# A change to a kernel

A Trainium2 kernel in Tile. Each change is traced through the code before it is run; then its result is given, and at the end why.

## The inputs

From the reference program:

~~~python
D_MODEL = 1024
BATCH = 1
SEQ = 1024
DEPTH = 1
DEC_BATCH = 1
DEC_SEQ = 64
PAST_LEN = 256
CHUNK = 64
Q_BLOCK = 128
HEAD_DIM = 64
FOX_HEADS = 4
DIFF_HEADS = 4
DIFF_DK = 32
DIFF_DV = 64
SB_HEADS = 4
GDN_HEADS = 4
GDN_DK = 64
GDN_DV = 64
CONV_WIDTH = 4
GDN_CHUNK = CHUNK
N_BRANCH = 4
BRANCH_W = 256
D_FF = -(-(8 * D_MODEL) // (3 * 256)) * 256
EPS = 1e-6
GDN_CONV_CH = GDN_HEADS * (2 * GDN_DK + GDN_DV)
FOX_COLS = 3 * FOX_HEADS * HEAD_DIM + FOX_HEADS
DIFF_COLS = 2 * DIFF_HEADS * 2 * DIFF_DK + DIFF_HEADS * DIFF_DV
SB_COLS = 3 * SB_HEADS * HEAD_DIM
GDN_COLS = GDN_CONV_CH + 2 * GDN_HEADS + GDN_HEADS * GDN_DV
GATE_COLS = N_BRANCH * D_MODEL
N_IN = FOX_COLS + DIFF_COLS + SB_COLS + GDN_COLS + GATE_COLS
SPLITS = (FOX_COLS, FOX_COLS + DIFF_COLS, FOX_COLS + DIFF_COLS + SB_COLS, FOX_COLS + DIFF_COLS + SB_COLS + GDN_COLS)
F32 = jnp.float32
kernel_name = 'hybrid_streaming_encoder_step'
_first_inputs = setup_inputs
_narrow_inputs = setup_inputs
~~~

The reference program's inputs, by name, type and shape:

~~~text
x_prompt: float32 [1, 1024, 1024]
x_sample: float32 [1, 64, 1024]
cache_fox_k: float32 [1, 1, 256, 4, 64]
cache_fox_v: float32 [1, 1, 256, 4, 64]
cache_fox_logf: float32 [1, 1, 256, 4]
cache_diff_k: float32 [1, 1, 256, 4, 64]
cache_diff_v: float32 [1, 1, 256, 4, 64]
cache_sb_k: float32 [1, 1, 256, 4, 64]
cache_sb_v: float32 [1, 1, 256, 4, 64]
state_gdn: float32 [1, 1, 4, 64, 64]
state_gdn_conv: float32 [1, 1, 3, 768]
norm1_g: float32 [1, 1024]
w_in: float32 [1, 1024, 7436]
b_fox_f: float32 [1, 4]
diff_lq1: float32 [1, 32]
diff_lk1: float32 [1, 32]
diff_lq2: float32 [1, 32]
diff_lk2: float32 [1, 32]
diff_subln_g: float32 [1, 64]
gdn_conv_w: float32 [1, 4, 768]
gdn_a_log: float32 [1, 4]
gdn_dt_bias: float32 [1, 4]
gdn_norm_g: float32 [1, 64]
w_branch: float32 [1, 4, 256, 1024]
w_out: float32 [1, 1024, 1024]
norm2_g: float32 [1, 1024]
w_ffn_gate: float32 [1, 1024, 2816]
w_ffn_up: float32 [1, 1024, 2816]
w_ffn_down: float32 [1, 2816, 1024]
final_norm_g: float32 [1024]
~~~

## The kernel

This version passes the check below. Parts that the changes do not touch are left out, as marked.

~~~python
import math
from contextlib import ExitStack
import concourse.bass as bass
import concourse.tile as tile
from concourse import mybir
from concourse.masks import make_identity
from concourse._compat import with_exitstack
F16 = mybir.dt.float16
BF16 = mybir.dt.bfloat16
F32 = mybir.dt.float32
AF = mybir.ActivationFunctionType
ALU = mybir.AluOpType
AX = mybir.AxisListType
PSUM = bass.MemoryType.PSUM
P = 128
D = 1024
KD = D // P
SEQ, SMP, PAST = 1024, 64, 256
T = SEQ + SMP
NT = 9
NH = 4
BW = 256
# ... lines 23 to 25 left out
OFF_FOX, OFF_DIFF, OFF_SB, OFF_GDN, OFF_GATE = 0, 772, 1540, 2308, 3340
OFF_ABZ = OFF_GDN + 768
PIECES = [(0, 364), (364, 364), (728, 360)]
WS = 32.0
IWS = 1.0 / WS
PS = 1024.0
IPS = 1.0 / PS
BIG = 1e30
LAM_INIT = 0.8 - 0.6 * math.exp(0.0)
HT = T // 2
GROUPS = (2, 4, 4, 4, 4, 4)
# ... lines 37 to 43 stand in the diff
def tile_hybrid_encoder(ctx, tc, i, o):
    nc = tc.nc
    act, vec, gps, pe, sync = nc.scalar, nc.vector, nc.gpsimd, nc.tensor, nc.sync
    def acopy(out, in_, scale=1.0):
        return act.activation(out, in_, AF.Copy, scale=scale)
    def stt(out, in0, s, in1, op0, op1):
        return vec.scalar_tensor_tensor(out=out, in0=in0, scalar=s, in1=in1, op0=op0, op1=op1)
    def tt(out, in0, in1, op, eng=None):
        return (eng or vec).tensor_tensor(out=out, in0=in0, in1=in1, op=op)
# ... lines 53 to 59 left out
    gs_ = ExitStack()
    gs = gs_.enter_context(tc.tile_pool(name="gs", bufs=1, side="right"))
    up = ctx.enter_context(tc.tile_pool(name="u", bufs=1))
    wp = ctx.enter_context(tc.tile_pool(name="w", bufs=2, reuse_waits="tile"))
    pp_ = ExitStack()
    pp = pp_.enter_context(tc.tile_pool(name="ps", bufs=1, space=PSUM))
    def pd(name="pd"):
        return pp.tile([P, 512], F32, tag="d", name=name, bufs=2)
# ... lines 68 to 81 left out
    def afsel(t, cols, cm, base, op, fill):
        gps.affine_select(out=t, in_=t, compare_op=op, fill=fill, base=base, pattern=cols, channel_multiplier=cm)
# ... lines 84 to 92 left out
    def load_unit(parts, n, kk=8):
        with tc.high_priority():
            return load_unit_(parts, n, kk, wt("wh"), wt("wl"))
# ... lines 96 to 98 left out
    def wt(tag):
# ... lines 100 to 104 left out
        return pool.tile([P, 8 * BW], F16, tag=tag, name=tag, bufs=2 if pool is wp else 1)
    def load_unit_(parts, n, kk, wh, wl, w32t=None):
        wh, wl = (a.rearrange("p (k c) -> p k c", k=8) for a in (wh, wl))
        for k0 in range(0, kk, 4):
            kn = min(4, kk - k0)
            w32 = w32t() if w32t else wp.tile([P, 4, BW], F32, tag="w32", name="w32", bufs=3)
            c = 0
            for src, r0, c0, w in parts:
                with tc.issue_after(ahead[0]) if ahead else ExitStack():
# ... lines 114 to 118 left out
            acopy(wh[:, k0:k0 + kn, :n], w32[:, :kn, :n], WS)
            stt(wl[:, k0:k0 + kn, :n], w32[:, :kn, :n], WS, wh[:, k0:k0 + kn, :n], ALU.mult, ALU.subtract)
        return wh, wl
    def gemm_b(ps, n, xh, xl, tok, wu, N, ks=None):
        wh, wl = wu
        K = wh.shape[1] if ks is None else ks
# ... lines 125 to 130 left out
    def gemm_2(ps, n, xh, xl, tok, wa, wb, N):
        for k in range(KD):
            for x, q in ((xh, 0), (xh, 1), (xl, 0)):
                for h, w in enumerate((wa, wb)):
                    pe.matmul(ps[h * n:h * n + n, :N], lhsT=x[:, k, tok:tok + n], rhs=w[q][:, k, :N],
                              start=(k == 0 and x is xh and q == 0), stop=(k == KD - 1 and x is xl))
    def gemm_a(ps, wu, m0, xh, xl, off, n, K):
        wh, wl = wu
        for k in range(K):
            a = wh[:, k, m0:m0 + P]
            b = wl[:, k, m0:m0 + P]
            pe.matmul(ps[:, :n], lhsT=a, rhs=xh[:, k, off:off + n], start=(k == 0), stop=False)
            pe.matmul(ps[:, :n], lhsT=a, rhs=xl[:, k, off:off + n], start=False, stop=False)
            mm = pe.matmul(ps[:, :n], lhsT=b, rhs=xh[:, k, off:off + n], start=False, stop=(k == K - 1))
        return mm
    def rms_to(pool, xt, n, g_bc, outh, outl, tok):
        u32 = pool.tile([P, D], F32, tag="nu", name="u32", bufs=2)
# ... lines 148 to 150 left out
        ts(rs[:n], ss[:n], 1.0 / D, EPS, ALU.mult, ALU.add, eng=gps)
        tt(rs[:n], rs[:n], mh[:n], ALU.pow, eng=gps)
        stt(u32[:n], xt[:n], rs[:n], g_bc[:n], ALU.mult, ALU.mult)
        for q in range(2):
# ... lines 155 to 159 left out
            acopy(hi, pv)
            tt(lo, pv, hi, ALU.subtract)
# ... lines 162 to 165 left out
    w_in = i["w_in"][0]
    pj_ = ExitStack()
    sp_ = ExitStack()
    wa_ = ExitStack()
    sp = sp_.enter_context(tc.tile_pool(name="sp", bufs=1, side="right", reuse_waits="tile"))
    pj = pj_.enter_context(tc.tile_pool(name="pj", bufs=1, side="right", reuse_waits="tile"))
    wa = wa_.enter_context(tc.tile_pool(name="wa", bufs=1, side="right", reuse_waits="tile"))
    u1 = up.tile([P, 2, KD, T], F16, tag="u", name="u1")
    uh, ul = u1[:, 0], u1[:, 1]
    with tc.tile_pool(name="n1", bufs=1, reuse_waits="tile") as n1:
        g1 = n1.tile([P, D], F32, name="g1")
        xts = []
        with tc.high_priority():
            for t in range(NT):
                xt = n1.tile([P, D], F32, tag="xt", name="xt", bufs=6)
                early = sync.dma_start(xt[:rows(t)], xrows(t))
                xts.append(xt)
                if t == 0:
                    sync.dma_start(g1, i["norm1_g"][0].partition_broadcast(P))
                    wua = load_unit_([(w_in, 0, OFF_ABZ, 264), (w_in, 0, OFF_FOX + 768, 4)], 268, 8,
                                     *(wa.tile([P, 8 * 268], F16, name="wa" + q) for q in "hl"),
                                     lambda: wa.tile([P, 4, 268], F32, tag="wa32", name="wa32", bufs=2))
        for t in range(NT):
            rms_to(n1, xts[t], rows(t), g1, uh, ul, t * P)
    zd = tc.dram_tile([T, BW], F32, name="zd")
    ckd = tc.dram_tile([NH, SEQ + PAST + SMP], F32, name="ckd")
    qd = {b: tc.dram_tile([T, 1024], F16, name="qd_" + b) for b in ("sb", "fox", "diff")}
    KW = SEQ + PAST + SMP
    kd_ = {b: tc.dram_tile([KW, 1024 if b == "diff" else 512], F16, name="kd_" + b) for b in ("sb", "fox", "diff")}
    vd = {b: tc.dram_tile([KW, 512], F16, name="vd_" + b) for b in ("sb", "fox", "diff")}
    od = {b: tc.dram_tile([2, P, 2, T], F16, name="od_" + b) for b in ("sb", "fox")}
    gtd = {b: tc.dram_tile([D, T], F32, name="gtd_" + b) for b in ("sb", "fox", "diff", "gdn")}
    for b in ("diff", "gdn"):
        od[b] = tc.dram_tile([T, 512], F16, name="od_" + b)
# ... lines 200 to 213 left out
    wu = wua
# ... lines 215 to 254 left out
    cmp_ = cm_.enter_context(tc.tile_pool(name="cm", bufs=1, side="right", reuse_waits="tile"))
# ... lines 256 to 271 left out
    gps.dma_start(ckd, cS)
    cm_.close()
# ... lines 274 to 277 left out
    def put_k(b, src, s, n, row, r0=0):
        r = slice(r0, r0 + n)
        if b == "diff":
            ks = pj.tile([P, 8, 4, 32], F16, tag="ks", name="ks", bufs=4)
            s8 = src.rearrange("p (a e) -> p a e", e=32)
            acopy(ks[r, :, 0:2, :], bc(s8[:, :, None, :], [n, 8, 2, 32]), s)
            for q in range(2):
                stt(ks[r, :, 2 + q, :], s8, s, ks[r, :, q, :], ALU.mult, ALU.subtract)
        else:
            ks = pj.tile([P, NH, 2, 64], F16, tag="ks", name="ks", bufs=4)
            s4 = src.rearrange("p (h e) -> p h e", h=NH)
            acopy(ks[r, :, 0, :], s4, s)
            stt(ks[r, :, 1, :], s4, s, ks[r, :, 0, :], ALU.mult, ALU.subtract)
        sync.dma_start(kd_[b][row:row + n], ks[r].rearrange("p h l e -> p (h l e)"))
    def put_v(b, src, s, n, row, r0=0):
        r = slice(r0, r0 + n)
        vs = pj.tile([P, NH, 2, 64], F16, tag="vs", name="vs", bufs=4)
        s4 = src.rearrange("p (h e) -> p h e", h=NH)
        acopy(vs[r, :, 0, :], s4, s)
        stt(vs[r, :, 1, :], s4, s, vs[r, :, 0, :], ALU.mult, ALU.subtract)
        sync.dma_start(vd[b][row:row + n], vs[r].rearrange("p h l e -> p (h l e)"))
    def put_q(b, src, n, t):
        s = -IWS if b == "fox" else IWS
        if b == "diff":
            qs = pj.tile([P, 8, 2, 2, 32], F16, tag="qs", name="qs", bufs=5)
            pv = src.rearrange("p (a e) -> p a e", e=32)
            acopy(qs[:n, :, :, 0, :], bc(pv[:, :, None, :], [n, 8, 2, 32]), s)
            for q in range(2):
                stt(qs[:n, :, q, 1, :], pv, s, qs[:n, :, q, 0, :], ALU.mult, ALU.subtract)
        else:
            qs = pj.tile([P, NH, 2, 2, 64], F16, tag="qs", name="qs", bufs=5)
            pv = src.rearrange("p (a e) -> p a e", e=64)
            acopy(qs[:n, :, 0, :, :], bc(pv[:, :, None, :], [n, NH, 2, 64]), s)
            for q in range(2):
                stt(qs[:n, :, 1, q, :], pv, s, qs[:n, :, 0, q, :], ALU.mult, ALU.subtract)
# ... lines 313 to 315 left out
    def proj_bank():
        nproj[0] += 1
        if not wide[0]:
            return pd()
        return (psc if nproj[0] % 2 else pd)()
    def project(b):
        off = br_off[b]
        wq = load_unit([(w_in, 0, off, BW)], BW)
        for t in range(8):
            ps = proj_bank()
            gemm_b(ps, P, uh, ul, t * P, wq, BW)
            with tc.high_priority():
                put_q(b, ps[:, :BW], P, t)
            yield 2.6
        for which, name in zip((1, 2), br_out[b]):
            wu = load_unit([(w_in, 0, off + which * BW, BW)], BW)
            put = put_k if which == 1 else put_v
            for j in range(2):
                c32 = pj.tile([P, BW], F32, tag="ev32", name="c32", bufs=4)
                sync.dma_start(c32, i["cache_" + name][0, 0, j * P:(j + 1) * P].rearrange("p h e -> p (h e)"))
                put(b, c32, 1.0, P, SEQ + j * P)
            for t in (8, 0, 1, 2, 3, 4, 5, 6, 7):
# ... lines 338 to 340 left out
                if t == 8 and which == 1:
                    r0 = SMP
                    gemm_2(ps, n, uh, ul, t * P, wq, wu, BW)
                else:
                    gemm_b(ps, n, uh, ul, t * P, wu, BW)
                r = slice(r0, r0 + n)
                with tc.high_priority():
                    if r0:
                        put_q(b, ps[:n, :BW], n, t)
                    e32 = pj.tile([P, BW], F32, tag="ev32", name="e32", bufs=4)
                    acopy(e32[r], ps[r, :BW], IWS)
# ... lines 352 to 357 left out
                yield 2.6
# ... lines 359 to 362 left out
    def chunks(W):
        return [(c, min(512, W - c)) for c in range(0, W, 512)]
    def p_tiles(W, n):
        nb = (W + P - 1) // P
        st = at.tile([P, 2, 1024], F16, tag="st", name="st", bufs=3)
        sv = st.rearrange("p a b -> p (a b)")[:, :2 * nb * P].rearrange("p (a b) -> p a b", a=2)
        if W % P:
            vec.memset(sv[:n, :, W:], 0.0)
        pt = at.tile([P, 16, P], F16, tag="pt", name="pt", bufs=4)
        def transpose():
            sync.dma_start_transpose(out=pt[:, 0:2 * nb, 0:n], in_=sv[:n].rearrange("p a b -> p (a b)"))
            return lambda hl, j, ks: pt[:ks, hl * nb + j, 0:n]
        return sv, transpose
# ... lines 376 to 383 left out
    def pv_pair(b, pair, t, n, vt, vl, pts):
        ps = pso("pv")
        nb = len(vl)
        for j, (vi, ks) in enumerate(vl):
            for q, (vh, ph) in enumerate(((0, 0), (1, 0), (0, 1))):
# ... lines 389 to 392 left out
        acopy(os_[:, 0, :n], ps[:, :n], IPS)
        stt(os_[:, 1, :n], ps[:, :n], IPS, os_[:, 0, :n], ALU.mult, ALU.subtract)
        gps.dma_start(od[b][pair, :, :, t * P:t * P + n], os_[:, :, :n])
    def load_kv(b, pair):
# ... lines 397 to 404 left out
        cs = slice(pair * 256, (pair + 1) * 256)
# ... lines 406 to 409 left out
        qt = at.tile([P, 4, P], F16, tag="qt", name="qt", bufs=3)
        sync.dma_start_transpose(out=qt[:, :, 0:n], in_=qd[b][t * P:t * P + n, pair * 512:(pair + 1) * 512])
        return qt
    dense, side = [], []
    debt = [0.0]
    def drain(gens, last=None):
        while gens if last is None else last in gens:
            for _ in gens[0]:
                pass
            gens.pop(0)
    def fill(us):
        debt[0] += us
        debt[0] = min(debt[0], us + 4.0)
        while dense and debt[0] > 0:
            c = next(dense[0], None)
            if c is None:
                dense.pop(0)
            else:
# ... lines 428 to 434 stand in the diff
            for t in QORD:
                n, kc, W, vl = qgeom(t)
                qt = load_q("sb", pair, t, n)
                pts = []
                for hp in range(2):
                    z = at.tile([P, 1024], F32, tag="wk", name="z", bufs=6)
                    e = at.tile([P, 1024], F32, tag="wk", name="e", bufs=6)
                    cu = at.tile([P, 1024], F32, tag="wk", name="cu", bufs=6)
                    for c0, w in chunks(W):
                        ps = psc()
                        diag = W - n - c0 if c0 + w == W else None
                        scores(ps, n, w, qt[:, 2 * hp, :n], qt[:, 2 * hp + 1, :n], kT[hp], kc + c0,
                               mk_sb if diag is not None else None, diag)
                        acopy(z[:n, c0:c0 + w], ps[:n, :w], 0.125)
                    act.activation(e[:n, :W], z[:n, :W], AF.Abs)
                    act.activation(e[:n, :W], e[:n, :W], AF.Exp, scale=-1.0)
                    act.activation(e[:n, :W], e[:n, :W], AF.Ln, bias=1.0)
                    ts(cu[:n, :W], z[:n, :W], 0.0, None, ALU.max)
                    r = cu[:n, :W][:, ::-1]
                    vec.tensor_tensor_scan(out=r, data0=r, data1=e[:n, :W][:, ::-1], initial=0.0,
                                           op0=ALU.add, op1=ALU.add)
                    tt(z[:n, :W], z[:n, :W], cu[:n, :W], ALU.subtract)
# ... lines 457 to 463 stand in the diff
    def attend_fox():
        for pair in range(2):
            kT, vt = load_kv("fox", pair)
            ckb = cb.tile([P, 2, KW], F32, tag="ckb", name="ckb", bufs=1)
            for hp in range(2):
                gps.dma_start(ckb[:, hp], ckd[2 * pair + hp].partition_broadcast(P))
            for t in QORD:
                n, kc, W, vl = qgeom(t)
                qt = load_q("fox", pair, t, n)
                pts = []
                for hp in range(2):
                    s = at.tile([P, 1024], F32, tag="wk", name="s", bufs=6)
                    mn = at.tile([P, 4], F32, tag="sm", name="mn", bufs=6)
                    for c, (c0, w) in enumerate(chunks(W)):
                        ps = psc()
                        diag = W - n - c0 if c0 + w == W else None
                        scores(ps, n, w, qt[:, 2 * hp, :n], qt[:, 2 * hp + 1, :n], kT[hp], kc + c0,
                               mk_fox if diag is not None else None, diag)
                        vec.tensor_tensor_reduce(
                            out=s[:n, c0:c0 + w], in0=ps[:n, :w], in1=ckb[:n, hp, kc + c0:kc + c0 + w], scale=0.125,
                            scalar=(3e38 if c == 0 else mn[:n, c - 1:c]), op0=ALU.add, op1=ALU.min,
                            accum_out=mn[:n, c:c + 1])
                    act.activation(s[:n, :W], s[:n, :W], AF.Exp, scale=-1.0, bias=mn[:n, c:c + 1], accum_out=mn[:n, 2:3])
                    vec.reciprocal(mn[:n, 3:4], mn[:n, 2:3])
# ... lines 488 to 494 stand in the diff
    lq = gs.tile([P, 4, 32], F32, name="lq")
    for j, nme in enumerate(("diff_lq1", "diff_lq2", "diff_lk1", "diff_lk2")):
        with tc.issue_after(early.ins):
            sync.dma_start(lq[:, j], i[nme][0].partition_broadcast(P))
    tt(lq[:, 0:2], lq[:, 0:2], lq[:, 2:4], ALU.mult)
    lam = gs.tile([P, 2], F32, name="lam")
    vec.tensor_reduce(out=lam, in_=lq[:, 0:2], op=ALU.add, axis=AX.X)
    act.activation(lam, lam, AF.Exp)
    nlam = gs.tile([P, 1], F32, name="nlam")
    stt(nlam, lam[:, 1:2], -LAM_INIT, lam[:, 0:1], ALU.add, ALU.subtract)
    gsub = gs.tile([P, 64], F32, name="gsub")
    with tc.issue_after(early.ins):
# ... lines 507 to 509 left out
    def diff_out(pair, t, n, nb, vl, vt, hp, pt, o32):
        po = pso("po")
        for j, (vi, ks) in enumerate(vl):
# ... lines 513 to 516 left out
        t32 = at.tile([P, 64], F32, tag="t64", name="t32", bufs=2)
        acopy(t32[:n], po[:n, 64:P], IPS)
        stt(o32[:n, hp], po[:n, 0:64], IPS, t32[:n], ALU.mult, ALU.add)
# ... lines 520 to 524 left out
        vec.tensor_reduce(out=ss[:n, 0:2], in_=sq[:n], op=ALU.add, axis=AX.X)
        ts(ss[:n, 0:2], ss[:n, 0:2], 1.0 / 64, EPS, ALU.mult, ALU.add, eng=gps)
        tt(ss[:n, 0:2], ss[:n, 0:2], mhb[:n, 0:2], ALU.pow, eng=gps)
# ... lines 528 to 530 left out
        acopy(os_[:n, 0], o32[:n])
        tt(os_[:n, 1], o32[:n], os_[:n, 0], ALU.subtract)
        gps.dma_start(od["diff"][t * P:t * P + n].rearrange("p (l r c) -> p l r c", l=2, r=2)[:, :, pair],
                          os_[:n].rearrange("p l h e -> p l (h e)"))
    def attend_diff():
        for pair in range(2):
            kT, vt = load_kv("diff", pair)
            for t in QORD:
                n, kc, W, vl = qgeom(t)
# ... lines 540 to 542 left out
                for hp in range(2):
                    sm = at.tile([P, 16], F32, tag="sm16", name="sm16", bufs=4)
                    pr = []
                    ch = chunks(W)
                    for c in range(2):
                        p = at.tile([P, 1024], F32, tag="wk", name="p", bufs=6)
                        pss = []
                        for cc, (c0, w) in enumerate(ch):
                            ps = psc()
                            m = mk_diff if (t < 8 and c0 + w == W) else None
                            scores(ps, n, w, qt[:, 2 * hp + c, :n], None, kT[2 * hp + c], kc + c0, m, W - n - c0)
                            vec.tensor_reduce(out=sm[:n, 2 * c + cc:2 * c + cc + 1], in_=ps[:n, :w], op=ALU.max, axis=AX.X)
                            pss.append(ps)
# ... lines 556 to 561 left out
                        for cc, (c0, w) in enumerate(ch):
# ... lines 563 to 569 left out
                        pr.append((p, sm[:n, l:l + 1]))
# ... lines 571 to 573 left out
                    stt(cf, cf, l1, nlam[:n], ALU.mult, ALU.mult)
                    vec.reciprocal(r1, l1)
                    ts(r1, r1, PS, None, ALU.mult)
                    stt(p1[:n, :W], p2[:n, :W], cf, p1[:n, :W], ALU.mult, ALU.add)
                    sv, tr = p_tiles(W, n)
                    acopy(sv[:n, 0, :W], p1[:n, :W], r1)
                    stt(sv[:n, 1, :W], p1[:n, :W], r1, sv[:n, 0, :W], ALU.mult, ALU.subtract)
                    pt = tr()
                    fill(FILL_DIFF * W / 2)
                    diff_out(pair, t, n, nb, vl, vt, hp, pt, o32)
    XG = 3 + SEQ + 3 + SMP
    def gdn_project(xg):
        for u2 in range(3):
            wu = load_unit([(w_in, 0, OFF_GDN + u2 * BW, BW)], BW)
            for m in range(2):
                for off, n in PIECES:
                    ps = pd()
                    gemm_a(ps, wu, m * P, uh, ul, off, n, KD)
                    np_ = min(n, SEQ - off)
                    with tc.high_priority():
                        acopy(xg[:, 2 * u2 + m, 3 + off:3 + off + np_], ps[:, :np_], IWS)
                        if np_ < n:
                            acopy(xg[:, 2 * u2 + m, XG - SMP:], ps[:, np_:n], IWS)
# ... lines 597 to 603 stand in the diff
    last_tanh = [None]
    def gdn_pass1(g1p, xg):
        ubd = g1p.tile([P, P], F32, name="ubd")
        vec.memset(ubd, 1.0)
        afsel(ubd, [[1, P]], -1, 0, ALU.is_ge, 0.0)
        vec.memset(ubd[0:64, 64:128], 0.0)
        half = g1p.tile([P, 2, P], F32, name="half")
        vec.memset(half, 0.0)
        vec.memset(half[0:64, 0, :], 1.0)
# ... lines 613 to 624 left out
        for c in range(2):
            sl = slice(64 * c, 64 * c + 64)
            tt(ekd[sl], gc[sl, 1 + c], gc[sl, 0], ALU.subtract)
# ... lines 628 to 634 left out
        stt(fac[:, :, 4], beta, 32.0, v3(egc), ALU.mult, ALU.mult)
# ... lines 636 to 640 left out
        gcd = tc.dram_tile([36, 2, 64], F32, name="gcd")
        gps.dma_start(gcd, gcs.rearrange("p (c i) -> p c i", c=2))
# ... lines 643 to 650 left out
        for j in range(6):
            with tc.issue_after(early.ins):
                sync.dma_start(wc[:, j], i["gdn_conv_w"][0][:, j * P:(j + 1) * P].rearrange("w p -> p w"))
        ts(wc, wc, 0.5, None, ALU.mult)
        def scores_of(t, n, gt, rec2):
# ... lines 656 to 661 left out
                                  rhs=gt[:, 0:2, h, 64 * c:64 * c + 64], start=(xy == 0), stop=(xy == 1))
            pm4 = pm.rearrange("p (h v i) -> p h v i", h=NH, v=2)
            dt_t = dT[:, t * NH:(t + 1) * NH]
            a32 = g1p.tile([P, NH, 64], F32, tag="a32", name="a32", bufs=1)
            n32 = g1p.tile([P, NH, 64], F32, tag="n32", name="n32", bufs=2)
            stt(n32[:n], pm4[:n, :, 1], -(2.0 ** -10), dt_t[:n], ALU.mult, ALU.mult)
            stt(a32[:n], pm4[:n, :, 0], 2.0 ** -5, dt_t[:n], ALU.mult, ALU.mult)
            ra = rec2[:, 1024:].rearrange("p (l h e) -> p l h e", l=2, h=NH)
            acopy(ra[:n, 0], a32[:n])
# ... lines 671 to 677 stand in the diff
            width = 512 if grp == 0 else 512 + 3 + SMP
            sT = g1p.tile([P, 6, 579], F32, tag="sT", name="sT", bufs=1)
            for j in range(6):
                xT = xg[:, j, lo:]
                if grp == 1:
                    gps.dma_start(o["p_gdn_conv"][0, 0][:, j * P:(j + 1) * P].rearrange("w p -> p w"), xT[:, 512:515])
                    gps.dma_start(o["s_gdn_conv"][0, 0][:, j * P:(j + 1) * P].rearrange("w p -> p w"), xT[:, 579:582])
                y = sT[:, j, :width]
                ts(y, xT[:, 0:width], wc[:, j, 0:1], None, ALU.mult)
                for q in range(1, 4):
                    stt(y, xT[:, q:q + width], wc[:, j, q:q + 1], y, ALU.mult, ALU.add)
                th = g1p.tile([P, 579], F32, tag="th", name="th", bufs=1)
                last_tanh[0] = act.activation(th[:, :width], y, AF.Tanh)
                conv = stt(y, th[:, :width], 1.0, y, ALU.add, ALU.mult)
                yield 0.3
            if grp == 0:
                with tc.issue_after(conv.ins):
                    tt(dT, dT, bc(gc[:, 0][:, :, None], [P, 36, 64]), ALU.subtract)
                    tt(dT, dT, bc(mge[:, None, :], [P, 36, 64]), ALU.add)
                    act.activation(dT, dT, AF.Exp)
            for t in (range(0, 4) if grp == 0 else range(4, 9)):
# ... lines 699 to 705 left out
                acopy(nat[:n].rearrange("p a e -> p (a e)"), pa[:n])
# ... lines 707 to 709 left out
                vec.tensor_reduce(out=rr[:n], in_=sq[:n], op=ALU.add, axis=AX.X)
                ts(rr[:n], rr[:n], EPS, None, ALU.add, eng=gps)
                tt(rr[:n], rr[:n], mhb[:n, 0:8], ALU.pow, eng=gps)
                ff = g1p.tile([P, 6, NH], F32, tag="ff", name="ff", bufs=2)
                tt(ff[:n, 0:2], fac[:n, t, 0:2], bc(rr[:n, None, 0:4], [n, 2, NH]), ALU.mult, eng=gps)
                tt(ff[:n, 2:6], fac[:n, t, 2:6], bc(rr[:n, None, 4:8], [n, 4, NH]), ALU.mult, eng=gps)
# ... lines 716 to 722 left out
                acopy(s12[:n, 0:12, 0, :], t12[:n, 0:12])
                tt(s12[:n, 0:12, 1, :], t12[:n, 0:12], s12[:n, 0:12, 0, :], ALU.subtract)
                acopy(s12[:n, 12:16], bc(t12[:n, 12:16, None, :], [n, NH, 2, 64]))
                tt(s12[:n, 16:20], bc(t12[:n, 12:16, None, :], [n, NH, 2, 64]), s12[:n, 12:16], ALU.subtract)
# ... lines 727 to 732 left out
                for rec, v in ((rec1, 4), (rec2, 5)):
                    r4 = rec[:, 0:1024].rearrange("p (l h d e) -> p l h d e", l=2, h=NH, d=2)
                    src = bc(tv[:n, v, :, None, :], [n, NH, 2, 64])
                    acopy(r4[:n, 0], src)
                    tt(r4[:n, 1], src, r4[:n, 0], ALU.subtract)
# ... lines 738 to 740 left out
                acopy(rv[:n, 0], vb[:n])
                tt(rv[:n, 1], vb[:n], rv[:n, 0], ALU.subtract)
                gps.dma_start(r1d[t, 0:n], rec1[:n])
                yield 0.5
                if len(behind) == 2:
                    scores_of(*behind.pop(0))
                behind.append((t, n, gt, rec2))
                yield 0.5
        for b in behind:
            scores_of(*b)
            yield 0.5
    def gdn_solve():
        NP = 17 * NH
# ... lines 754 to 767 stand in the diff
                tt(X[:, :, 0:j, j + 1:32], X[:, :, 0:j, j + 1:32], tj, ALU.add)
                behind.__exit__(None, None, None)
                if j % 3 == 0:
                    yield 0.0
            for q in range(2):
                vec.memset(X[:, q].rearrange("p j i -> p (j i)")[:, 0:1024:33], 1.0)
            gps.dma_start(xd, X.rearrange("p b j i -> p (b j i)"))
            for q in range(2):
                vec.tensor_copy(tmp.rearrange("p (i j) -> p i j", j=32),
                                X[:, 0, :, 16 * q:16 * q + 16].rearrange("p j i -> p i j"))
                gps.dma_start(xtd[:, 512 * q:512 * q + 512], tmp)
    def new_state(S32, Sh, Sl):
        acopy(Sh, S32, 16.0)
        stt(Sl, S32, 16.0, Sh, ALU.mult, ALU.subtract)
    def gdn_seq(g3):
        ttbd = []
        for q in range(2):
            a = g3.tile([P, 2, NH, P], F16, name=f"ttbd{q}")
            vec.memset(a, 0.0)
            ttbd.append(a)
        t32s = []
        for q in range(2):
# ... lines 790 to 792 left out
            t32s.append(a)
        vhs = []
        for q in range(2):
            a = g3.tile([P, 2, NH, 64], F16, name=f"vh{q}")
            vec.memset(a, 0.0)
            vhs.append(a)
# ... lines 799 to 806 left out
        for t in [8] + list(range(8)):
# ... lines 808 to 810 left out
            if t in (8, 0):
                Sh, Sl = fresh_state()
                new_state(S32, Sh, Sl)
            t32 = t32s[t % 2]
            t11 = g3.tile([P, NH, 32], F32, tag="t11", name="t11", bufs=2)
            y21 = g3.tile([P, NH, 32], F32, tag="y21", name="y21", bufs=2)
            xtv = xtd.rearrange("(n h) (j i) -> n j h i", h=NH, i=32)
            xv = xd.rearrange("(n h) (b j i) -> n b j h i", h=NH, b=2, i=32)
            for c in range(nch):
# ... lines 820 to 826 stand in the diff
            for c in range(nch):
                lo_, up_ = slice(64 * c, 64 * c + 32), slice(64 * c + 32, 64 * c + 64)
                for h in range(NH):
                    pe.matmul(py[up_, 32 * h:32 * h + 32], lhsT=t32[lo_, h, 32:64], rhs=t11[lo_, h], start=True, stop=True)
                vec.tensor_copy(y21[up_], py[up_, 0:128].rearrange("p (h e) -> p h e", h=NH))
                for h in range(NH):
                    pe.matmul(px[lo_, 32 * h:32 * h + 32], lhsT=y21[up_, h], rhs=t32[up_, h, 32:64], start=True, stop=True)
                vec.tensor_copy(t32[lo_, :, 32:64], px[lo_, 0:128].rearrange("p (h e) -> p h e", h=NH))
            bd = ttbd[t % 2]
            for c in range(nch):
                sl = slice(64 * c, 64 * c + 64)
                acopy(bd[sl, 0, :, sl], t32[sl])
                tt(bd[sl, 1, :, sl], t32[sl], bd[sl, 0, :, sl], ALU.subtract)
# ... lines 840 to 853 left out
            for h in range(NH):
                for q, (a, b) in enumerate(((0, 0), (0, 1), (1, 0))):
                    pe.matmul(pu[:n, h * 64:h * 64 + 64], lhsT=bd[:n, a, h, 0:n], rhs=vb[:n, b, h], start=(q == 0), stop=(q == 2))
            for h in range(NH):
                for q, (a, b) in enumerate(((0, 0), (0, 1), (1, 0))):
                    pe.matmul(pk[:, h * P:h * P + n], lhsT=kbe[:n, a, h], rhs=bd[:n, b, h, 0:n], start=(q == 0), stop=(q == 2))
            u0 = g3.tile([P, NH, 64], F32, tag="u0", name="u0", bufs=2)
            acopy(u0[:n].rearrange("p h e -> p (h e)"), pu[:n, 0:256], 16.0)
            kc = g3.tile([P, NH, P], F16, tag="kc", name="kc", bufs=2)
            pk4 = pk.rearrange("p (h i) -> p h i", h=NH)
            acopy(kc[:, :, :n], pk4[:, :, :n])
            tt(kc[64:128, :, :n], pk4[64:128, :, :n], kc[64:128, :, :n], ALU.subtract)
            zt = g3.tile([P, BW], F32, tag="zt", name="ztg", bufs=2)
            gps.dma_start(zt[:n], zd[t * P:t * P + n])
            z4g = zt.rearrange("p (h e) -> p h e", h=NH)
            po = pgd("pog")
            for c in range(nch):
                sl = slice(64 * c, 64 * c + 64)
                e4 = eg[:, c, t * NH:(t + 1) * NH]
                pks = pgd("pks")
                for h in range(NH):
                    pe.matmul(pks[sl, h * 64:h * 64 + 64], lhsT=kc[:, h, sl], rhs=Sh[:, h], start=True, stop=False)
                    pe.matmul(pks[sl, h * 64:h * 64 + 64], lhsT=kc[:, h, sl], rhs=Sl[:, h], start=False, stop=True)
# ... lines 877 to 880 left out
                stt(vn[sl].rearrange("p h e -> p (h e)"), pks[sl, 0:256], -(2.0 ** -5),
                    u0[sl].rearrange("p h e -> p (h e)"), ALU.mult, ALU.add)
                acopy(vh[sl, 0], vn[sl])
                tt(vh[sl, 1], vn[sl], vh[sl, 0], ALU.subtract)
                pds = pgd("pds")
                for h in range(NH):
                    for q, (a, b) in enumerate(((0, 0), (0, 1), (1, 0))):
                        pe.matmul(pds[:, h * 64:h * 64 + 64], lhsT=kd[:, a, h], rhs=vh[:, b, h], start=(q == 0), stop=(q == 2))
                for h in range(NH):
                    dst = po[sl, h * 64:h * 64 + 64]
                    pe.matmul(dst, lhsT=qe[:, h, sl], rhs=Sh[:, h], start=True, stop=False)
                    pe.matmul(dst, lhsT=qe[:, h, sl], rhs=Sl[:, h], start=False, stop=False)
# ... lines 893 to 895 left out
                stt(S32.rearrange("p h e -> p (h e)"), pds[:, 0:256], 2.0 ** -9, S1.rearrange("p h e -> p (h e)"), ALU.mult, ALU.add)
# ... lines 897 to 899 left out
                yield 0.0
            if t == 8:
                gps.dma_start(o["s_gdn_state"][0, 0].rearrange("h d e -> d h e"), S32[0:64])
            if t == 7:
                gps.dma_start(o["p_gdn_state"][0, 0].rearrange("h d e -> d h e"), S32[0:64])
            sq = g3.tile([P, NH, 64], F32, tag="sqo", name="sqo", bufs=1)
            pov = po[:n, 0:256].rearrange("p (h e) -> p h e", h=NH)
            act.activation(sq[:n], pov, AF.Square)
            ss = g3.tile([P, NH], F32, tag="sso", name="sso", bufs=2)
            vec.tensor_reduce(out=ss[:n], in_=sq[:n], op=ALU.add, axis=AX.X)
            ts(ss[:n], ss[:n], 2.0 ** -18 / 64, EPS, ALU.mult, ALU.add, eng=gps)
            tt(ss[:n], ss[:n], mhb[:n, 0:NH], ALU.pow, eng=gps)
            tt(z4g[:n], z4g[:n], bc(ss[:n, :, None], [n, NH, 64]), ALU.mult)
            tt(z4g[:n], z4g[:n], pov, ALU.mult)
            os_ = g3.tile([P, 2, BW], F16, tag="osg", name="osg", bufs=2)
            acopy(os_[:n, 0], zt[:n])
            tt(os_[:n, 1], zt[:n], os_[:n, 0], ALU.subtract)
            gps.dma_start(od["gdn"][t * P:t * P + n], os_[:n].rearrange("p l c -> p (l c)"))
    bidx = {"fox": 0, "diff": 1, "sb": 2, "gdn": 3}
    def spill_gates(b, sp):
        j = bidx[b]
        for d2 in range(4):
            wu = load_unit([(w_in, 0, OFF_GATE + j * D + d2 * BW, BW)], BW)
            for m in range(2):
                d = 2 * d2 + m
                for off, n in PIECES:
                    pg = pd("pgs")
                    gemm_a(pg, wu, m * P, uh, ul, off, n, KD)
                    th = sp.tile([P, 364], F32, tag="ths", name="ths", bufs=2)
                    with tc.high_priority():
                        acopy(th[:, :n], pg[:, :n], 0.5 * IWS)
                    gps.dma_start(gtd[b][d * P:(d + 1) * P, off:off + n], th[:, :n])
                    yield 3.7
    with tc.tile_pool(name="gp1", bufs=1, side="right", reuse_waits="tile") as g1p:
        xg = g1p.tile([P, 6, XG], F32, name="xg")
        vec.memset(xg[:, :, 0:3], 0.0)
        with tc.issue_after(early.ins):
            for j in range(6):
                sync.dma_start(xg[:, j, 3 + SEQ:6 + SEQ], i["state_gdn_conv"][0, 0][:, j * P:(j + 1) * P].rearrange("w p -> p w"))
        ahead.append(early.ins)
# ... lines 940 to 946 stand in the diff
    ap_ = ExitStack()
    at = ap_.enter_context(tc.tile_pool(name="at", bufs=1, reuse_waits="tile"))
    with tc.issue_after(last_tanh[0].ins):
# ... lines 950 to 973 stand in the diff
    mT = up.tile([P, 2, KD, T], F16, tag="u", name="mT")
    w3p = ctx.enter_context(tc.tile_pool(name="w3", bufs=1, reuse_waits="tile"))
    w3.append(w3p)
    w_out = i["w_out"][0]
    wus = []
    def load_out(c):
        if len(wus) < 3:
            slots = [wt("wh"), wt("wl")]
        else:
            slots = [w3p.tile([P, 8 * BW], F16, name="wo" + q) for q in "hl"]
        wus.append((c, load_unit_([(w_out, 0, c * BW, BW)], BW, 8, *slots)))
    gt_pool = gp_.enter_context(tc.tile_pool(name="gates", bufs=1, reuse_waits="tile"))
# ... lines 986 to 988 left out
    mg = [(brp if d < 3 else gt_pool).tile([P, T], F32, tag=f"mg{d}", name=f"mg{d}") for d in range(KD)]
    order = ("sb", "fox", "diff", "gdn")
    for bi, b in enumerate(order):
        j = bidx[b]
        oT = brp.tile([P, 2, 2, T], F16, tag="oT", name="oT", bufs=2)
        if b in ("sb", "fox"):
            for pr in range(2):
                gps.dma_start(oT[:, :, pr], od[b][pr])
        else:
            sync.dma_start_transpose(out=oT.rearrange("p l r t -> p (l r) t"), in_=od[b])
        wbh = brp.tile([P, 2, D], F16, tag="wbh", name="wbh", bufs=2)
        wbl = brp.tile([P, 2, D], F16, tag="wbl", name="wbl", bufs=2)
        for k in range(2):
            w32 = wp.tile([P, 4, BW], F32, tag="w32", name="wb32", bufs=3)
            wv = w32.rearrange("p a b -> p (a b)")[:, :D]
            sync.dma_start(wv, wbr[j, k * P:(k + 1) * P])
            acopy(wbh[:, k], wv, WS)
            stt(wbl[:, k], wv, WS, wbh[:, k], ALU.mult, ALU.subtract)
# ... lines 1007 to 1009 left out
        for d, (off, n) in [(d, PIECES[p]) for p in (0, 2, 1) for d in range(KD)] if last else \
                [(d, p) for d in range(KD) for p in PIECES]:
            th = (brp if bi == 0 else gt_pool).tile([P, 364], F32, tag=("th0" if bi == 0 else "th"), name="thg",
                                                    bufs=(4 if bi == 0 else 12))
            sync.dma_start(th[:, :n], gtd[b][d * P:(d + 1) * P, off:off + n])
            act.activation(th[:, :n], th[:, :n], AF.Tanh)
            pt = pbk[nb_[0] % len(pbk)]("ptb")
            nb_[0] += 1
            last_ptb = gemm_a(pt, (wbh, wbl), d * P, oT[:, 0], oT[:, 1], off, n, 2)
            if bi == 0:
                stt(mg[d][:, off:off + n], th[:, :n], 1.0, pt[:, :n], ALU.add, ALU.mult)
            else:
                stt(th[:, :n], th[:, :n], 1.0, pt[:, :n], ALU.add, ALU.mult)
                tt(mg[d][:, off:off + n], mg[d][:, off:off + n], th[:, :n], ALU.add,
                   eng=vec if (d % 3 == 2 if last else off >= 728) else gps)
            if last:
                sl = slice(off, off + n)
                acopy(mT[:, 0, d, sl], mg[d][:, sl], 0.5 * IWS)
                stt(mT[:, 1, d, sl], mg[d][:, sl], 0.5 * IWS, mT[:, 0, d, sl], ALU.mult, ALU.subtract)
    gp_.close()
    br_.close()
    sp_.close()
    gs_.close()
    xp_ = ctx.enter_context(tc.tile_pool(name="X", bufs=1, reuse_waits="tile"))
    X = xp_.tile([P, 2, 28, HT], F16, name="X")
    op_ = ExitStack()
    opool = op_.enter_context(tc.tile_pool(name="op", bufs=1, reuse_waits="tile"))
    x2p = ctx.enter_context(tc.tile_pool(name="x2", bufs=1, side="right", reuse_waits="tile"))
    Sp = ctx.enter_context(tc.tile_pool(name="S", bufs=1, side="right", reuse_waits="tile"))
    x2a = x2p.tile([P, NT, D], F32, name="x2a")
    x2 = [x2a[:, t] for t in range(NT)]
    g2 = opool.tile([P, D], F32, tag="g2", name="g2")
# ... lines 1042 to 1045 left out
    HK = D // 2
    def norm_into(xt, n, u32, junk):
# ... lines 1048 to 1050 left out
        ts(rs[:n], ss[:n], 1.0 / D, EPS, ALU.mult, ALU.add, eng=gps)
        tt(rs[:n], rs[:n], mh[:n], ALU.pow, eng=gps)
        stt(u32[:n], xt[:n], rs[:n], g2[:n], ALU.mult, ALU.mult)
    xlo = [None]
    def norm_pair(xa, xb, n, col, last=False):
# ... lines 1056 to 1060 left out
        if xb is None:
            sync.dma_start(ub_[:n], xa[n:2 * n])
            norm_into(ub_, n, ub_, T3_.rearrange("p a b -> p (a b)")[:, :D])
        else:
            norm_into(xb, n, ub_, ub_)
        tt(T3_[:n, 0], ub[:n, 0], ua[:n, 0], ALU.subtract)
        tt(ub[:n, 0], ub[:n, 1], ub[:n, 0], ALU.subtract)
        tt(T3_[:n, 1], ub[:n, 1], T3_[:n, 0], ALU.subtract)
        tt(T3_[:n, 2], ua[:n, 1], T3_[:n, 1], ALU.subtract)
        for src, b0, nb in ((ua, 0, 2), (ub, 2, 2), (T3_, 4, 3)):
            if last and b0 == 2:
                yield
            sh = opool.tile([P, 3, HK], F16, tag="nst", name="nsh", bufs=4)
            sl = opool.tile([P, 3, HK], F16, tag="nst", name="nsl", bufs=4)
            acopy(sh[:n, :nb], src[:n])
            xlo[0] = tt(sl[:n, :nb], src[:n], sh[:n, :nb], ALU.subtract)
            for hl, st in ((0, sh), (1, sl)):
                sync.dma_start_transpose(out=X[:, hl, 4 * b0:4 * (b0 + nb), col:col + n],
                                         in_=st[:n, :nb].rearrange("p a b -> p (a b)"))
    pob = (pd, pgd, pd, pgd)
    def out_tile(t, c, wu):
# ... lines 1082 to 1084 left out
        with tc.issue_after(last_ptb.ins):
            gemm_b(ps, n, mT[:, 0], mT[:, 1], t * P, wu, BW)
        cs = slice(c * BW, (c + 1) * BW)
        stt(x2[t][:n, cs], ps[:n, :BW], IWS, x2[t][:n, cs], ALU.mult, ALU.add)
# ... lines 1089 to 1092 left out
    def out_sample():
        for (ca, wa_), (cb2, wb_) in (wus[0:2], wus[2:4]):
            ps = pob[nb_[0] % len(pob)]("pout")
            nb_[0] += 1
            with tc.issue_after(last_ptb.ins):
                gemm_2(ps, SMP, mT[:, 0], mT[:, 1], 8 * P, wa_, wb_, BW)
            for r, c in ((slice(0, SMP), ca), (slice(SMP, P), cb2)):
                cs = slice(c * BW, (c + 1) * BW)
                stt(x2[8][r, cs], ps[r, :BW], IWS, x2[8][r, cs], ALU.mult, ALU.add)
# ... lines 1102 to 1105 left out
    for t in PAIRED:
        if t == 8:
            out_sample()
        else:
            for c, wu in wus:
                out_tile(t, c, wu)
        norm_rest = out_pair(t)
        next(norm_rest, None)
    pp_.close()
# ... lines 1115 to 1117 left out
    with tc.tile_pool(name="ps2", bufs=1, space=PSUM) as pf:
        hbig = up.tile([P, HSLOT, 2, T], F16, tag="u", name="hT")
        def bank(tag):
            return pf.tile([P, 512], F32, tag=tag, name="p" + tag, bufs=2)
        def w32t(k, c):
            a = wp.tile([P, 4, BW], F32, tag="w32", name="w32f", bufs=3)
            return a.rearrange("p a b -> p (a b)")[:, :k * c].rearrange("p (k c) -> p k c", k=k)
        def ffn_weights(f):
            with tc.high_priority():
                g32 = w32t(8, P)
                u32 = w32t(8, P)
                for dst, src in ((g32, wg), (u32, wuu)):
                    (gps if f < 2 else sync).dma_start(dst, src[:, f * P:(f + 1) * P].rearrange("(k p) c -> p k c", p=P))
                if f == 1:
                    wait_x = tc.issue_after(xlo[0].ins)
# ... lines 1133 to 1155 left out
        def prod(ps, w, xb, c0, n, start, after=None):
# ... lines 1157 to 1166 left out
        def ffn_block(f, piece_major=False):
# ... lines 1168 to 1171 left out
            def tmp(tag):
                if ft is not None:
                    return ft.tile([P, 288], F32, tag=tag, name=tag, bufs=2)
                if tag == "p1":
                    t0.append(opool.tile([P, 3, 256], F32, tag="nst", name="t0", bufs=4))
                return t0[0][:, ("p1", "U2", "p5").index(tag)]
            def tmp2(tag):
                if ft is not None:
                    return ft.tile([P, 2, 288], F32, tag=tag, name=tag, bufs=2)
                if tag == "s2":
                    t0.append(opool.tile([P, 2, 2, 256], F32, tag="g2", name="t2", bufs=1))
# ... lines 1183 to 1234 left out
            if piece_major:
# ... lines 1236 to 1242 left out
                ft = ctx.enter_context(tc.tile_pool(name="ft", bufs=1, side="right", reuse_waits="tile"))
# ... lines 1244 to 1250 left out
        def down(f0, hts):
            K = len(hts)
# ... lines 1253 to 1290 left out
        for t in (8, 0, 1, 2, 3, 4, 5, 6, 7):
# ... lines 1292 to 1302 left out
            behind = tc.issue_after(acc[t + 1].ins) if t < 7 else ExitStack()
# ... lines 1304 to 1318 left out
def kernel(**inputs):
# ... lines 1320 to 1325 left out
    arrays, ins, outs = {}, {}, {}
    for name in _INS:
        a = _np.ascontiguousarray(inputs[name])
        arrays[f"in_{name}_dram"] = a
        ins[name] = nc.dram_tensor(f"in_{name}_dram", a.shape, _mybir.dt.from_np(a.dtype), kind="ExternalInput").ap()
    for name, shape in _OUTS:
        outs[name] = nc.dram_tensor(f"out_{name}_dram", shape, _mybir.dt.float32, kind="ExternalOutput").ap()
# ... lines 1333 to 1336 left out
~~~

## The check

Each version is built for the chip and then run in the instruction-level simulator with its race detector on. The run must end, and the outputs must be finite and agree with the reference within bounds. A version can fail by a data race, a semaphore race, a deadlock, NaN or inf, wrong values, a read of memory that it has not written, or a refusal by the build. The simulator fills memory that was never written with NaN and refuses most reads of bytes that still belong to an earlier tile. Tile gives a tile its slot at its first write; tiles of one tag take their slots in the order in which the code first writes them, while other ready work may be reordered; a deadlock over slots is found when the kernel is built.

## Change 1, to the kernel above

~~~diff
--- before.py
+++ after.py
@@ -37,7 +37,7 @@
 HSLOT = 6
 PAIRED = (8, 0, 4, 1, 5, 2, 6, 3, 7)
 QORD = (7, 6, 5, 4, 3, 2, 8, 1, 0)
-FILL_SB, FILL_FOX, FILL_DIFF, FILL_GDN = 0.0143, 0.006, 0.0155, 8
+FILL_SB, FILL_FOX, FILL_DIFF, FILL_GDN = 0.0143, 0.0085, 0.0155, 8
 def rows(t):
     return P if t < 8 else SMP
 @with_exitstack
@@ -428,7 +428,7 @@
                 debt[0] -= c
         if side and next(side[0], None) is None:
             side.pop(0)
-    sb_mark = [None]
+    at_mark = [None]
     def attend_sb():
         for pair in range(2):
             kT, vt = load_kv("sb", pair)
@@ -457,7 +457,7 @@
                     act.activation(z[:n, :W], z[:n, :W], AF.Exp)
                     sv, tr = p_tiles(W, n)
                     acopy(sv[:n, 0, :W], z[:n, :W], PS)
-                    sb_mark[0] = stt(sv[:n, 1, :W], z[:n, :W], PS, sv[:n, 0, :W], ALU.mult, ALU.subtract)
+                    stt(sv[:n, 1, :W], z[:n, :W], PS, sv[:n, 0, :W], ALU.mult, ALU.subtract)
                     pts.append(tr())
                 fill(FILL_SB * W)
                 pv_pair("sb", pair, t, n, vt, vl, pts)
@@ -488,7 +488,7 @@
                     ts(mn[:n, 3:4], mn[:n, 3:4], PS, None, ALU.mult)
                     sv, tr = p_tiles(W, n)
                     acopy(sv[:n, 0, :W], s[:n, :W], mn[:n, 3:4])
-                    stt(sv[:n, 1, :W], s[:n, :W], mn[:n, 3:4], sv[:n, 0, :W], ALU.mult, ALU.subtract)
+                    at_mark[0] = stt(sv[:n, 1, :W], s[:n, :W], mn[:n, 3:4], sv[:n, 0, :W], ALU.mult, ALU.subtract)
                     pts.append(tr())
                 fill(FILL_FOX * W)
                 pv_pair("fox", pair, t, n, vt, vl, pts)
@@ -597,7 +597,7 @@
     r1d = tc.dram_tile([NT, P, 1536], F16, name="r1d")
     r2d = tc.dram_tile([NT, P, 1536], F16, name="r2d")
     qed = tc.dram_tile([T, 512], F16, name="qed")
-    nd = tc.dram_tile([18, NH, 64, 64], F32, name="nd")
+    nd = tc.dram_tile([18, NH, 3, 32, 32], F32, name="nd")
     xd = tc.dram_tile([17 * NH, 2048], F32, name="xd")
     xtd = tc.dram_tile([17 * NH, 1024], F32, name="xtd")
     eg = gs.tile([P, 2, 36], F32, name="eg")
@@ -671,7 +671,9 @@
             tt(ra[:n, 1], a32[:n], ra[:n, 0], ALU.subtract)
             sync.dma_start(r2d[t, 0:n], rec2[:n])
             for c in range(1 if t == 8 else 2):
-                gps.dma_start(nd[2 * t + c].rearrange("h j i -> j h i"), n32[64 * c:64 * c + 64])
+                for b, (j0, i0) in enumerate(((0, 0), (32, 32), (0, 32))):
+                    gps.dma_start(nd[2 * t + c, :, b].rearrange("h j i -> j h i"),
+                                  n32[64 * c + j0:64 * c + j0 + 32, :, i0:i0 + 32])
         behind = []
         for grp in range(2):
             lo = 512 * grp
@@ -754,14 +756,12 @@
         with tc.tile_pool(name="gp2", bufs=1, side="right", reuse_waits="tile") as g2p:
             X = g2p.tile([NP, 2, 32, 32], F32, name="X")
             tmp = g2p.tile([NP, 512], F32, name="tmpx")
-            for q in range(2):
-                sl = slice(32 * q, 32 * q + 32)
-                gps.dma_start(X[:, q], nd[0:17, :, sl, sl].rearrange("n h j i -> (n h) j i"))
+            gps.dma_start(X.rearrange("p b j i -> p b (j i)"), nd[0:17, :, 0:2].rearrange("n h b j i -> (n h) b (j i)"))
             for _ in range(3):
                 yield 0.0
             for j in range(1, 31):
                 r = 31 - j
-                behind = tc.issue_after(sb_mark[0].ins) if j == 1 else ExitStack()
+                behind = tc.issue_after(at_mark[0].ins) if j == 1 else ExitStack()
                 behind.__enter__()
                 tj = tmp[:, :2 * j * r].rearrange("p (b c i) -> p b c i", b=2, c=j)
                 tt(tj, bc(X[:, :, 0:j, j:j + 1], [NP, 2, j, r]), bc(X[:, :, j:j + 1, j + 1:32], [NP, 2, j, r]), ALU.mult)
@@ -820,7 +820,7 @@
                 up, dn = slice(64 * c, 64 * c + 32), slice(64 * c + 32, 64 * c + 64)
                 sync.dma_start(t32[up, :, 0:32], xv[2 * t + c, 0])
                 sync.dma_start(t32[dn, :, 32:64], xv[2 * t + c, 1])
-                sync.dma_start(t32[up, :, 32:64], nd[2 * t + c, :, 0:32, 32:64].rearrange("h j i -> j h i"))
+                sync.dma_start(t32[up, :, 32:64], nd[2 * t + c, :, 2].rearrange("h j i -> j h i"))
                 sync.dma_start(t11[64 * c:64 * c + 32], xtv[2 * t + c])
             py = pgd("py")
             px = pgd("px")
@@ -940,7 +940,7 @@
         gdn_project(xg)
         ahead.clear()
         proj = [project(b) for b in ("sb", "fox", "diff")]
-        dense += proj
+        dense += proj[0:2]
         for w in gdn_pass1(g1p, xg):
             fill(w * FILL_GDN)
     drain(dense, proj[0])
@@ -950,24 +950,26 @@
         pre = act.preload_act_table_set("natural_log_exp_and_others")
     wide[0] = False
     with tc.issue_after(pre.ins):
-        side.append(gdn_solve())
+        dense += [spill_gates(b, sp) for b in gtd]
         attend_sb()
-    drain(dense)
-    drain(side)
-    pj_.close()
+    drain(dense, proj[1])
     cb_ = ExitStack()
     cb = cb_.enter_context(tc.tile_pool(name="cb", bufs=1, side="right", reuse_waits="tile"))
+    dense.insert(0, proj[2])
+    side.append(gdn_solve())
+    attend_fox()
+    drain(dense, proj[2])
+    drain(side)
+    cb_.close()
+    pj_.close()
     gd_ = ExitStack()
     g3 = gd_.enter_context(tc.tile_pool(name="gp3", bufs=1, side="right", reuse_waits="tile"))
-    dense += [spill_gates(b, sp) for b in gtd]
     side.append(gdn_seq(g3))
-    attend_fox()
+    attend_diff()
     drain(side)
     gd_.close()
-    cb_.close()
     br_ = ExitStack()
     brp = br_.enter_context(tc.tile_pool(name="br", bufs=1, side="right", reuse_waits="tile"))
-    attend_diff()
     drain(dense)
     ap_.close()
     gp_ = ExitStack()
~~~

### Trace

1. The hunks, in order.
- `FILL_FOX` goes from 0.006 to 0.0085: the amount of dense work that each fox fill pulls.
- `sb_mark` becomes `at_mark`. The stt in `attend_sb` no longer sets it, and the second stt in `attend_fox` does.
- `nd` changes from [18, NH, 64, 64] to [18, NH, 3, 32, 32]. Pass 1 writes three blocks per chunk, X is loaded by one DMA, and `t32[up, :, 32:64]` reads block 2.
- `dense` receives only `proj[0:2]` during pass 1.
- The four `spill_gates` generators join `dense` before `attend_sb`. They use tags "wh", "wl", "w32", PSUM tag "d" and pool `sp`.
- After `attend_sb` only `proj[1]` is drained. `cb` opens over `pj`, `proj[2]` is inserted at index 0, `gdn_solve` runs beside `attend_fox`, and `gdn_seq` runs beside `attend_diff`.

2. `at_mark`: who sets it before `at_mark[0].ins` is read? `gdn_solve` is advanced by one `next` per `fill` and yields 0.0 three times before j = 1. The j == 1 line is therefore reached on the fourth `fill` of `attend_fox`. By then `at_mark[0] = stt(...)` has run eight times (two hp per t). The edge goes from an earlier Vector instruction to a later one on Vector. Closed.

3. `nd` blocks. The writer's b = 0 takes rows 0..31 and columns 0..31, b = 1 takes (32, 32), and b = 2 takes rows 0..31 and columns 32..63. The old reads were X[:, q] from the diagonal blocks q = 0, 1 and t32 from rows 0:32, columns 32:64. These match blocks 0, 1 and 2. For t = 8 only c = 0 is written, which is nd[16]. The reader takes nd[0:17], so the unwritten nd[17] is not read. In "(n h)" the strides are 3*1024 for h and 4*3*1024 for n, which merge. Per partition the load is [2, 1024] on both sides, 68 partitions. The SBUF side of the writer is n32[64c+j0 : +32, :, i0:i0+32], whose partitions come from dim 0 alone. Closed.

4. Pool nesting on the right side. `cb` opens over `pj`, and gp2 opens over `cb` inside `gdn_solve`. That generator needs 3 + 10 yields (j = 3, 6, ..., 30) and then ends. `attend_fox` has 18 fills, and `drain(side)` precedes `cb_.close()`. Then `pj` closes, `g3` opens, `drain(side)` runs, `g3` closes and `br` opens. Last in, first out holds. The space total cannot be formed from the printed lines.

5. The slots of "wh". `wt` ends in `bufs=2 if pool is wp else 1`. The lines that choose the pool are left out, but `w3.append(w3p)` comes only after the attention, so `wp` with two slots is what the printed lines show here. Can a generator now be suspended while it still needs a unit, with another generator put in front of it? `dense.insert(0, proj[2])` does that if `dense[0]` is a started spill. Within one generator list run front to back this did not arise: the projections were drained before the spills were added.

6. How far does `dense` get before the insert? `fill` adds `us` to `debt` and pulls while debt > 0, so debt is at most 0 afterwards and the `us + 4.0` cap never binds while dense is non-empty. Total cost pulled is then the first sum that reaches the total of `us`.
- Pass 1, printed yields: 12 × 0.3, 9 × (0.5 + 0.5) and 2 × 0.5 make 13.6, and ×8 gives 108.8. Further yields in left-out lines cannot be excluded.
- `attend_sb`: `qgeom` is left out. W = 128(t + 1) for t < 8 and 320 for t = 8 gives 4928 per pair and 9856 for two. Times 0.0143 this is 140.9.
- Each projection has 8 + 2 × 9 = 26 yields of 2.6, or 67.6, so two cost 135.2.
Together 249.7 is pulled. After both projections 114.5 remains, and at 3.7 per yield that is 31 spill yields (30 reach only 246.2). Even if no pass 1 fill had helped, 140.9 exceeds the 67.6 of fox, so a spill has started in every case.

7. Where does yield 31 stop? One spill generator has 4 units × 2 m × 3 pieces = 24 yields. Generator "sb" is finished. Generator "fox" has made 7: its first unit used 6, and its second unit has done one piece of six. Five `gemm_a` calls on that `wu` remain. Only a count divisible by 6 would leave no open unit.

8. `drain(dense, proj[1])` does not help: `proj[1]` is already out of the list, so the loop `last in gens` ends at once with the spill still suspended. `proj[2]` then goes in front and runs to its end before the spill continues, by fills or by `drain(dense, proj[2])`.

9. Slots by hand. Call the open spill unit N.
- `wq` of diff is N+1 and takes the other slot, free once the spill's first unit has been read.
- `wu` for K is N+2 and needs the slot of N. N is released only after all its accessors, and five `gemm_a` calls on it stand later in the code.
Can those five be moved ahead, since their operands are ready? Each writes `pg = pd("pgs")`, PSUM tag "d" with bufs=2. Tiles of one tag are first written in code order. The K and V banks of `project("diff")` come from `proj_bank()`, which with `wide[0] = False` returns `pd()`, the same tag "d". They stand before the spill's remaining `pg` tiles.

10. The cycle closes. The K matmuls that read `wu` (from t = 8, `gemm_2(..., wq, wu, BW)`, on) wait for N+2 to be loaded. N+2 waits for the release of N. N waits for the spill's later `gemm_a`. That `gemm_a` waits for its turn in tag "d" behind the later K banks, whose first matmuls read N+2. `high_priority` in `load_unit` alters priority only and frees no slot. Tag "wl" holds the same cycle.

11. Remaining places. The spills read `uh`, `ul`, and `mT` takes tag "u" only after `drain(dense)`. Pool `sp` stays open until after the gates are merged. `gtd` is read only after that drain. `attend_diff` uses no `ckb`, so closing `cb` first is sound. The qd, kd_ and vd rows of diff are traced by `drain(dense, proj[2])` before `attend_diff` reads them. These close.

12. Weighing. The `nd` layout, the mark and the pool nesting hold. The one fault is the suspended gate spill: with the printed costs it stops at yield 31, inside a unit. `proj[2]` placed in front then asks for a third "wh" slot, while the bank order of tag "d" keeps the holder from finishing. The forecast is a deadlock over slots found at build. What could spare it is a left-out yield that moves the count to a multiple of 6, or a different pool choice in `wt`.

Verdict before the run: it deadlocks (chance of passing: 22 in 100).

### Result

The version deadlocked.

~~~text
DeadlockException: Deadlock detected!
Tile wh_6643 (needed by I-6647, InstActivation from kernel.py::48) is waiting for a slot of tag 'wh' (without tag= or offset=, a tile's tag is its name) of pool 'w' (bufs=2); all of that tag's slots are held by wh_6048, wh_6207.
Tile w32_7464 (needed by I-7465, InstDMACopy from kernel.py::114) is waiting for a slot of tag 'w32' (without tag= or offset=, a tile's tag is its name) of pool 'w' (bufs=3); all of that tag's slots are held by w32_6645, w32_6649, w32_7460.
Tile qt_9886 (needed by I-9887, InstDmaTransposeAnt from kernel.py::411) is waiting for a slot of tag 'qt' (without tag= or offset=, a tile's tag is its name) of pool 'at' (bufs=3); all of that tag's slots are held by qt_8514, qt_9046, qt_9487.
If the tiles on a line above must be live at the same time, raise bufs= for their tag or give some of them another tag.
  line 1335, in kernel: with _tile.TileContext(nc, schedule_with_timeline_sim=True) as tc:
~~~

## Trying a fix

Steps 5 to 10 found this fault: `wh_6643` is likely N+2, the K unit of `proj[2]`, and the holders `wh_6048` and `wh_6207` likely N and N+1. The `w32` and `qt` lines likely follow from it. The repair tried here finishes the started spill before `proj[2]`.

~~~diff
--- before.py
+++ after.py
@@ -956,5 +956,5 @@
     cb_ = ExitStack()
     cb = cb_.enter_context(tc.tile_pool(name="cb", bufs=1, side="right", reuse_waits="tile"))
-    dense.insert(0, proj[2])
+    dense.insert(1, proj[2])
     side.append(gdn_solve())
     attend_fox()
~~~

At index 1, `proj[2]` starts only when the suspended spill is exhausted, so code order gives its last `gemm_a` calls their "d" banks before the K unit asks for a "wh" slot. `drain(dense, proj[2])` finishes both before `attend_diff`, and `pj` stays open that long. Pool order and sizes stay as they were. What remains is a second fault hidden by the deadlock, since left-out lines bear on it; the slot cycle itself should be gone. Chance of passing: 82 in 100.

The patched version passed the check.

The run confirms that the build and simulator accept the new order; it did not run on a chip. Which unit each message name stands for stays likely. The patch cures the fault and gives up part of the overlap in `attend_fox`: by the printed costs 17 gate pieces go first, where five would free the slot, so fills reach only about eight of the 26 pieces of `proj[2]`. Neither `FILL_FOX` nor the `nd` layout was tested alone.

## Why change 1 failed

The deciding rule comes from the check's text: tiles of one tag are first written in code order, so a suspended holder of a "wh" slot cannot take its "d" banks before a projection put in front of it. Before the change, `drain(dense)` emptied the list before the gate generators joined, and nothing was inserted ahead of them. The patch restores front-to-back order for the started generator and leaves the check as strict as it was.

On a chip. The build stops while the instructions are being ordered, so no program exists and nothing reaches a chip.

The trace in hindsight. Steps 5 to 10 decided it. The message settles the pool choice left open in step 5: 'wh' of pool 'w' has bufs=2 and is full. One detail of step 1 is false: it names a second stt in `attend_fox`, but the printed code has only one there. Nothing later rests on it. The count of 31 spill yields in steps 6 and 7 holds on recounting, but it assumed the W values of the left-out `qgeom` and no further yields in left-out lines; the message does not print it. The "wl" cycle of step 10 is not named in the message. The patched version keeps the `nd` layout, the mark and the pool order of steps 2 to 4.

To carry over. When a generator is inserted ahead of others that fills advance piecemeal, check whether the one displaced is suspended with a tile that still has readers, and count the slots of that tag and the order of any tag both share.
